# A change to a kernel

A Trainium2 kernel in raw Bass. Each change is traced through the code before it is run; then its result is given, and at the end why.

## The inputs

From the reference program:

~~~python
D_MODEL = 1024
BATCH = 1
SEQ = 512
DEPTH = 1
RET_HEADS = 4
RET_DK = 128
RET_DV = 128
RET_WIDTH = RET_HEADS * RET_DV
RET_CHUNK = 128
ROPE_BASE = 10000.0
DIFF_HEADS = 4
DIFF_DK = 64
DIFF_DV = 128
DIFF_WIDTH = DIFF_HEADS * DIFF_DV
Q_BLOCK = 128
MIX_WIDTH = RET_WIDTH + DIFF_WIDTH
COL_SIZES = (RET_HEADS * RET_DK, RET_HEADS * RET_DK, RET_WIDTH, RET_WIDTH,
             DIFF_HEADS * 2 * DIFF_DK, DIFF_HEADS * 2 * DIFF_DK, DIFF_WIDTH)
IN_COLS = sum(COL_SIZES)
COL_SPLITS = tuple(int(s) for s in np.cumsum(COL_SIZES)[:-1])
PEER_HEADS = 8
PEER_N_KEYS = 128
PEER_N_EXPERTS = PEER_N_KEYS * PEER_N_KEYS
PEER_D_QUERY = 256
PEER_D_HALF = PEER_D_QUERY // 2
PEER_TOPK = 16
PEER_TOKEN_CHUNK = 128
DEEPNORM_ALPHA = (2.0 * DEPTH) ** 0.25
DEEPNORM_BETA = (8.0 * DEPTH) ** -0.25
LN_EPS = 1e-5
kernel_name = "hymba_retnet_diffattn_peer_deepnorm"
_drawn_inputs = setup_inputs
def setup_inputs(seed: int = 0) -> dict:
    key = jax.random.key(seed)
    ks = jax.random.split(key, 24)
    nrm = lambda k, shape, s: jax.random.normal(k, shape, jnp.float32) * s
    L = DEPTH
    beta = DEEPNORM_BETA
    col_scale = jnp.concatenate([
        jnp.full((COL_SIZES[0] + COL_SIZES[1],), 1.0),
        jnp.full((COL_SIZES[2],), beta),
        jnp.full((COL_SIZES[3] + COL_SIZES[4] + COL_SIZES[5],), 1.0),
        jnp.full((COL_SIZES[6],), beta),
    ]).astype(jnp.float32)
    w_in = nrm(ks[1], (L, D_MODEL, IN_COLS), D_MODEL ** -0.5) * col_scale
    return {
        "x": nrm(ks[0], (BATCH, SEQ, D_MODEL), 1.0),
        "w_in": w_in,
        "ret_gn_g": 1.0 + nrm(ks[2], (L, RET_WIDTH), 0.02),
        "ret_gn_b": nrm(ks[3], (L, RET_WIDTH), 0.02),
        "diff_lambda_q1": nrm(ks[4], (L, DIFF_DK), 0.1),
        "diff_lambda_k1": nrm(ks[5], (L, DIFF_DK), 0.1),
        "diff_lambda_q2": nrm(ks[6], (L, DIFF_DK), 0.1),
        "diff_lambda_k2": nrm(ks[7], (L, DIFF_DK), 0.1),
        "diff_subln_g": 1.0 + nrm(ks[8], (L, DIFF_WIDTH), 0.02),
        "w_out": nrm(ks[9], (L, MIX_WIDTH, D_MODEL), MIX_WIDTH ** -0.5 * beta),
        "ln1_g": 1.0 + nrm(ks[10], (L, D_MODEL), 0.02),
        "ln1_b": nrm(ks[11], (L, D_MODEL), 0.02),
        "peer_w_query": nrm(ks[12], (L, D_MODEL, PEER_HEADS * PEER_D_QUERY), D_MODEL ** -0.5),
        "peer_sub_keys": nrm(ks[13], (L, PEER_HEADS, 2, PEER_N_KEYS, PEER_D_HALF), PEER_D_HALF ** -0.5),
        "peer_u": nrm(ks[14], (L, PEER_N_EXPERTS, D_MODEL), D_MODEL ** -0.5),
        "peer_v": nrm(ks[15], (L, PEER_N_EXPERTS, D_MODEL), beta),
        "ln2_g": 1.0 + nrm(ks[16], (L, D_MODEL), 0.02),
        "ln2_b": nrm(ks[17], (L, D_MODEL), 0.02),
    }
def setup_inputs(seed=0):
    import zlib
    import numpy as np
    out = dict(_drawn_inputs(seed))
    spreads = {}
    factors = {'ret_gn_g': 3.17, 'ret_gn_b': 3.066, 'diff_subln_g': 2.763, 'ln2_g': 2.856, 'ln2_b': 2.874}
    for name, (base, spread) in spreads.items():
        noise = np.random.default_rng([zlib.crc32(name.encode()), seed]).standard_normal(out[name].shape)
        drawn = base * np.exp(spread * noise) if base else spread * noise
        out[name] = __import__('jax').numpy.asarray(drawn.astype(out[name].dtype))
    for name, factor in factors.items():
        out[name] = (out[name] * factor).astype(out[name].dtype)
    return out
~~~

## The kernel

This version passes the check below. Parts that the changes do not touch are left out, as marked.

~~~python
import concourse.bass as bass
from concourse import mybir
from contextlib import ExitStack
fp32 = mybir.dt.float32
i32 = mybir.dt.int32
u32 = mybir.dt.uint32
ALU = mybir.AluOpType
ACT = mybir.ActivationFunctionType
AX = mybir.AxisListType
P = 128
S = 512
D = 1024
KD = D // P
NB = S // P
H = 4
HW = 512
DK = 64
HC = 16
PH = 8
TOPK = 16
E = PH * TOPK
ALPHA = 2.0 ** 0.25
LAMBDA_INIT = 0.8 - 0.6
EPS = 1e-5
LOWEST = -3.0e38
MASKED = -1.0e30
WAVES = [[0], [1, 2, 3]]
NW = 2
RING = 8
HALF = RING // 2
LAG = 40
U_GROUPS = E // RING
V_GROUPS = (E - LAG) // RING
MIXED = (NB - 1) * E // HALF
TAIL = LAG // RING
AT_V, AT_MIXED = U_GROUPS, U_GROUPS + V_GROUPS
AT_TAIL = AT_MIXED + MIXED
QUARTER = E // 4
PERIOD = QUARTER // HALF
PE_SLOTS = [3, 5, 7]
DVE_SLOT = 1
DVE_TAIL = [r for r in range(RING) if r not in PE_SLOTS]
RQ, RK, RV, RG, DQ, DKK, DV = range(7)
WIN, WOUT, WQ = 7, 2, 4
PER_WAVE = WIN + WOUT + WQ
def proj_fills():
    out = []
    for w, blocks in enumerate(WAVES):
        for g in range(WIN):
            if g in (DQ, DKK):
                out += [(w, g, h, "act") for h in (range(H) if w else [None])]
            else:
                out += [(w, g, b, "dve" if g in (RQ, RK, RG) else "act") for b in blocks]
    return out
FILLS = proj_fills()
def takes(n, who):
    return sum(f[3] == who for f in FILLS[:n])
def rots(n):
    return sum(f[1] in (RQ, RK) for f in FILLS[:n])
def gates(n):
    return sum(f[1] == RG for f in FILLS[:n])
def tiles_before(b):
    return b * (b + 1) // 2
def turn_of(b):
    return (b * E - (E - LAG)) // HALF
def build(nc, x, xT, w_in, ret_gn_g, ret_gn_b, lq1, lk1, lq2, lk2, subln_g, w_out, ln1_g, ln1_b,
          w_query, keysT, peer_u, peer_v, ln2_g, ln2_b, decay, rope, ident_in, mask_in, decay_far, out):
    ctx = ExitStack()
    with ctx:
        def sb(name, shape, dt=fp32):
            return ctx.enter_context(nc.sbuf_tensor(name, shape, dt))
        def sem(name):
            return ctx.enter_context(nc.semaphore(name))
# ... lines 74 to 88 left out
        ident = sb("ident", [P, P])
        mask = sb("mask", [P, P])
        ring = sb("ring", [P, RING, D])
# ... lines 92 to 111 left out
        gate = sb("gate", [P, NB * E])
        diag = sb("diag", [P, 2, len(PE_SLOTS), P])
# ... lines 114 to 129 left out
        W = ctx.enter_context(nc.psum_tensor("W", [P, 4, HW], fp32))
        X = ctx.enter_context(nc.psum_tensor("X", [P, D], fp32))
        ACC = ctx.enter_context(nc.psum_tensor("ACC", [P, D], fp32))
# ... lines 133 to 143 left out
        row_landed = [sem(f"row_landed{i}") for i in range(RING)]
# ... lines 145 to 170 left out
        diag_ready = sem("diag_ready")
        lam_exp_ready = sem("lam_exp_ready")
        diag_tick = sem("diag_slot_checked")
# ... lines 174 to 182 left out
        slot_used = [sem(f"slot_used{i}") for i in range(RING)]
        weights_ready = sem("weights_ready")
        low_added = sem("low_added")
        sum_read = sem("sum_read")
# ... lines 187 to 193 left out
        def wslot(w, i):
            n = w * PER_WAVE + i
            return n % NW, 16 * (n // NW + 1)
        @block.sync
        def _(sp):
            def wait_used(w, i):
                if i < WIN:
                    sp.wait_ge(proj_ready, sum(f[:2] <= (w, i) for f in FILLS))
                elif i < WIN + WOUT:
                    sp.wait_ge(mixer_ready, 2 * WAVES[w][-1] + i - WIN + 1)
                else:
                    s = i - WIN - WOUT
                    sp.wait_ge(query_ready, (4 + 4 * (s + 1)) if w else s + 1)
            def load_w(w, i):
                n = w * PER_WAVE + i
                if n >= NW:
                    wait_used(*divmod(n - NW, PER_WAVE))
                if i < WIN:
                    src = w_in[:, i * HW:(i + 1) * HW]
                elif i < WIN + WOUT:
                    src = w_out[:, (i - WIN) * HW:(i - WIN + 1) * HW]
                else:
                    j = i - WIN - WOUT
                    src = w_query[:, j * HW:(j + 1) * HW]
                src = src.rearrange("(k p) n -> p k n", p=P)
                sp.dma_start(wt[:, n % NW, :, :], src).then_inc(w_landed[n % NW], 16)
            xT_k = xT.rearrange("(k p) t -> p k t", p=P)
            x_b = x.rearrange("(b p) d -> p b d", p=P)
            sp.dma_start(actT[:, :, 0:P], xT_k[:, :, 0:P]).then_inc(xT_landed, 16)
            load_w(0, 0)
            sp.dma_start(rp[:], rope.rearrange("c (b p) n -> p c b n", p=P)).then_inc(rope_landed, 16)
            sp.dma_start(ident[:], ident_in).then_inc(rope_landed, 16)
            for i in range(1, WIN):
                load_w(0, i)
            for i, v in enumerate((lq1, lk1, lq2, lk2)):
                sp.dma_start(lam_in[:, i, :], v.partition_broadcast(P)).then_inc(lam_landed, 16)
            sp.dma_start(mask[:], mask_in).then_inc(tabs_landed, 16)
            sp.dma_start(dec[:], decay).then_inc(tabs_landed, 16)
            for i, v in enumerate((ret_gn_g, ret_gn_b, subln_g)):
                sp.dma_start(gn[:, i, :], v.partition_broadcast(P)).then_inc(tabs_landed, 16)
            load_w(0, WIN)
            sp.dma_start(xs[:, 0, :], x_b[:, 0, :]).then_inc(x_landed, 16)
            load_w(0, WIN + 1)
            for i, v in enumerate((ln1_g, ln1_b)):
                sp.dma_start(lng[:, i, :], v.partition_broadcast(P)).then_inc(ln1_landed, 16)
            sp.dma_start(keys[:], keysT).then_inc(keys_landed, 16)
            load_w(0, WIN + WOUT)
            sp.dma_start(actT[:, :, P:S], xT_k[:, :, P:S]).then_inc(xT_rest_landed, 16)
            load_w(0, WIN + WOUT + 1)
            sp.dma_start(xs[:, 1:NB, :], x_b[:, 1:NB, :]).then_inc(x_rest_landed, 16)
            for i in range(WIN + WOUT + 2, PER_WAVE):
                load_w(0, i)
            for i in range(PER_WAVE):
                load_w(1, i)
            sp.wait_ge(x1_ready, NB)
            for i, v in enumerate((ln2_g, ln2_b)):
                sp.dma_start(lng[:, i, :], v.partition_broadcast(P)).then_inc(ln2_landed, 16)
            for b in range(NB):
                sp.wait_ge(block_done, b + 1)
                sp.dma_start(out[b * P:(b + 1) * P, :], xs[:, b, :]).then_inc(stored, 16)
            sp.wait_ge(stored, 16 * NB)
        @block.gpsimd
        def _(pool):
            nc.gpsimd.iota(iota_i[:], pattern=[[1, TOPK]], base=0, channel_multiplier=0).then_inc(iota_ready, 1)
            for r in range(RING):
                nc.gpsimd.sem_inc(slot_used[r], 1)
            def fetch(table, r, half, c, n):
                pool.wait_ge(slot_used[r], n + 1)
                nc.gpsimd.sem_inc(staged_tick, 1)
                pool.indirect_dma_start(
                    out=ring[:, r, :], out_offset=None, in_=table,
                    in_offset=bass.IndirectOffsetOnAxis(ap=stage[:, half, c:c + 1], axis=0),
                ).then_inc(row_landed[r], 16)
            def one_table(table, first, n, half, staged_before):
                nc.gpsimd.tensor_copy(stage[:, half, :], idx[:, bass.ds(first, RING)]).then_inc(staged, 1)
                pool.wait_ge(staged, staged_before + 1)
                for r in range(RING):
                    fetch(table, r, half, r, n)
            def both_tables(first_u, first_v, n, half, staged_before):
                nc.gpsimd.tensor_copy(stage[:, half, 0:HALF], idx[:, bass.ds(first_u, HALF)]).then_inc(staged, 1)
                nc.gpsimd.tensor_copy(stage[:, half, HALF:RING], idx[:, bass.ds(first_v, HALF)]).then_inc(staged, 1)
                pool.wait_ge(staged, staged_before + 2)
                for r in range(RING):
                    fetch(peer_v if r % 2 else peer_u, r, half, r // 2 + HALF * (r % 2), n)
            per = QUARTER // RING
            with pool.Fori(0, 4) as quarter:
                pool.wait_ge(experts_ready, quarter + 1)
                for j in range(per):
                    n = quarter * per + j
                    one_table(peer_u, quarter * QUARTER + j * RING, n, j % 2, n)
            for i in range(V_GROUPS):
                n = AT_V + i
                one_table(peer_v, i * RING, n, n % 2, n)
            with pool.Fori(0, MIXED // PERIOD) as quarter:
                pool.wait_ge(experts_ready, quarter + 5)
                for j in range(PERIOD):
                    both_tables(quarter * QUARTER + (E + j * HALF), quarter * QUARTER + (E - LAG + j * HALF),
                                quarter * PERIOD + (AT_MIXED + j), (AT_MIXED + j) % 2,
                                quarter * (2 * PERIOD) + (AT_MIXED + 2 * j))
            for i in range(TAIL):
                n = AT_TAIL + i
                one_table(peer_v, NB * E - LAG + i * RING, n, n % 2, AT_MIXED + 2 * MIXED + i)
        @block.tensor
        def _(pe):
            fill = [0]
            def turn(n):
                pe.wait_ge(rot_ready, n + 1)
                if n:
                    pe.wait_ge(rot_taken, n)
                for h in range(H):
                    last = nc.tensor.transpose(W[:, 3, h * P:(h + 1) * P], work[:, h * P:(h + 1) * P], ident[:])
                last.then_inc(rot_turned, 1)
            def project(w, blocks):
                toks = slice(blocks[0] * P, (blocks[-1] + 1) * P)
                n_tok = len(blocks) * P
                turned = 0
                for g in range(WIN):
                    slot, landed = wslot(w, g)
                    pe.wait_ge(w_landed[slot], landed)
                    wide_tile = g in (DQ, DKK)
                    parts = (range(H) if w else [None]) if wide_tile else blocks
                    for part in parts:
                        n = fill[0]
                        assert FILLS[n][:3] == (w, g, part)
                        if n >= 3:
                            who = FILLS[n - 3][3]
                            pe.wait_ge(proj_taken_act if who == "act" else proj_taken_dve, takes(n - 2, who))
                        bank = W[:, n % 3, :]
                        if not wide_tile:
                            for k in range(KD):
                                last = nc.tensor.matmul(bank, actT[:, k, part * P:(part + 1) * P],
                                                        wt[:, slot, k, :], start=(k == 0), stop=(k == KD - 1))
                        else:
                            for h in (range(H) if part is None else [part]):
                                at = h * P if part is None else 0
                                for k in range(KD):
                                    last = nc.tensor.matmul(bank[:, at:at + n_tok], wt[:, slot, k, h * P:(h + 1) * P],
                                                            actT[:, k, toks], start=(k == 0), stop=(k == KD - 1))
                        last.then_inc(proj_ready, 1)
                        fill[0] += 1
                        if n and FILLS[n - 1][0] == w and FILLS[n - 1][1] in (RQ, RK):
                            turn(rots(n) - 1)
                return
            def retention(w, b):
                q = b - WAVES[w][0]
                for jb in range(b + 1):
                    n = tiles_before(b) + jb
                    if jb < 2:
                        if b in (0, 1):
                            pe.wait_ge(proj_taken_act, takes(fill[0], "act"))
                            pe.wait_ge(proj_taken_dve, takes(fill[0], "dve"))
                            pe.wait_ge(rot_taken, rots(fill[0]))
# ... lines 346 to 361 left out
            def diff(w, b):
                q = b - WAVES[w][0]
                keys_n = (b + 1) * P
                def score(h):
                    if h:
                        pe.wait_ge(exps_ready, H * b + h)
                    for c in range(2):
                        last = nc.tensor.matmul(W[:, c, 0:keys_n], dqT[c * DK:(c + 1) * DK, h, q * P:(q + 1) * P],
                                                dkT[c * DK:(c + 1) * DK, h, 0:keys_n], start=True, stop=True)
                    last.then_inc(diff_scored, 1)
                score(0)
                for h in range(H):
                    if h < H - 1:
                        score(h + 1)
                    n = H * b + h
                    pe.wait_ge(a_ready, n + 1)
                    if n and h:
                        pe.wait_ge(a_taken, n)
                    for kb in range(b + 1):
                        last = nc.tensor.transpose(W[:, 3, kb * P:(kb + 1) * P], probs[:, 0, kb * P:(kb + 1) * P], ident[:])
                    last.then_inc(a_turned, 1)
                    pe.wait_ge(a_taken, n + 1)
# ... lines 384 to 389 left out
            def mixer_out(w, b):
                pe.wait_ge(mix_ready, b + 1)
                for half in range(2):
                    for k in range(4):
                        c = 4 * half + k
                        last = nc.tensor.transpose(W[:, half, k * P:(k + 1) * P], work[:, c * P:(c + 1) * P], ident[:])
                    last.then_inc(mix_turned, 1)
                pe.wait_ge(mix_taken, 2 * (b + 1))
                for half in range(2):
                    slot, landed = wslot(w, WIN + half)
                    pe.wait_ge(w_landed[slot], landed)
                    for k in range(KD):
                        last = nc.tensor.matmul(W[:, 2 + half, :], mixT[:, k, :], wt[:, slot, k, :],
                                                start=(k == 0), stop=(k == KD - 1))
                    last.then_inc(mixer_ready, 1)
                pe.wait_ge(x1_ready, b + 1)
                for half in range(2):
                    for k in range(4):
                        c = 4 * half + k
                        last = nc.tensor.transpose(W[:, half, k * P:(k + 1) * P], xs[:, b, c * P:(c + 1) * P], ident[:])
                    last.then_inc(x1_turned, 1)
            def query(w, blocks):
                n_tok = len(blocks) * P
                toks = slice(blocks[0] * P, (blocks[-1] + 1) * P)
                pe.wait_ge(x1_taken, 2 * (blocks[-1] + 1))
                pe.wait_ge(keys_landed, 16)
                fq = 16 if w else 4
                for s in range(WQ):
                    slot, landed = wslot(w, WIN + WOUT + s)
                    pe.wait_ge(w_landed[slot], landed)
                    for i in range(4):
                        n = (4 + 4 * s + i) if w else s
                        if (w or i == 0) and n - (4 if w else 0) >= 2:
                            pe.wait_ge(query_taken, n - 1)
                        dst = W[:, 2 + n % 2, 0:n_tok] if w else W[:, 2 + n % 2, i * P:(i + 1) * P]
                        for k in range(KD):
                            last = nc.tensor.matmul(dst, wt[:, slot, k, i * P:(i + 1) * P], actT[:, k, toks],
                                                    start=(k == 0), stop=(k == KD - 1))
                        if w or i == 3:
                            last.then_inc(query_ready, 1)
                    pe.wait_ge(query_taken, (4 + 4 * (s + 1)) if w else s + 1)
                    for j in range(len(blocks)):
                        n = (4 if w else 0) + s * len(blocks) + j
                        if n - (4 if w else 0) >= 2:
                            pe.wait_ge(scores_stored, n - 1)
                        for i in range(4):
                            last = nc.tensor.matmul(W[:, n % 2, i * P:(i + 1) * P], qq[:, i, j * P:(j + 1) * P],
                                                    keys[:, 4 * s + i, :], start=True, stop=True)
                        last.then_inc(keys_scored, 1)
            def add_rows(b):
                def group(n, odd, diags, start=False, stop=False):
                    for m, r in enumerate(PE_SLOTS):
                        pe.wait_ge(row_landed[r], n * 16 + 16)
                        pe.wait_ge(diag_ready, diags + (m + 1))
                        for half in range(2):
                            last = nc.tensor.matmul(
                                ACC[:, half * HW:(half + 1) * HW], diag[:, odd, m, :], ring[:, r, half * HW:(half + 1) * HW],
                                start=start and m == 0, stop=stop and m == len(PE_SLOTS) - 1)
                        last.then_inc(slot_used[r], 1)
                k = len(PE_SLOTS)
                lo = max(turn_of(b), 0)
                hi = turn_of(b + 1) if b < NB - 1 else MIXED + TAIL
                if b:
                    pe.wait_ge(sum_read, b)
                group(AT_MIXED + lo, (AT_MIXED + lo) % 2, lo * k, start=True)
                pairs = (hi - lo - 2) // 2
                with pe.Fori(0, pairs) as i:
                    for j in range(2):
                        at = lo + 1 + j
                        group(i * 2 + (AT_MIXED + at), (AT_MIXED + at) % 2, i * (2 * k) + at * k)
                for at in range(lo + 1 + 2 * pairs, hi):
                    group(AT_MIXED + at, (AT_MIXED + at) % 2, at * k, stop=at == hi - 1)
            pe.wait_ge(xT_landed, 16)
            pe.wait_ge(rope_landed, 32)
            for w, blocks in enumerate(WAVES):
                if w:
                    pe.wait_ge(scores_stored, 4)
                    pe.wait_ge(xT_rest_landed, 16)
                project(w, blocks)
                for b in blocks:
                    retention(w, b)
                    diff(w, b)
                    mixer_out(w, b)
                query(w, blocks)
            for b in range(NB):
                add_rows(b)
        @block.scalar
        def _(act):
            fill = [0]
            def take_rotated(w):
                n = rotated[0]
                f = [f for f in FILLS if f[1] in (RQ, RK)][n]
                act.wait_ge(rot_turned, n + 1)
                b = f[2]
                q = b - WAVES[w][0]
                dst = qT[:, :, q * P:(q + 1) * P] if f[1] == RQ else kT[:, :, b * P:(b + 1) * P]
                nc.scalar.activation(dst, W[:, 3, :].rearrange("p (h t) -> p h t", h=H), ACT.Copy).then_inc(rot_taken, 1)
                rotated[0] += 1
            rotated = [0]
            def project(w, blocks):
                n_tok = len(blocks) * P
                toks = slice(blocks[0] * P, (blocks[-1] + 1) * P)
                for f in [f for f in FILLS if f[0] == w]:
                    n = fill[0]
                    g, part = f[1], f[2]
                    bank = W[:, n % 3, :]
                    if g == RG:
                        act.wait_ge(proj_ready, n + 1)
                        act.wait_ge(rot_ready, rots(n))
                        act.wait_ge(proj_taken_dve, takes(n, "dve"))
                        nc.scalar.activation(work[:, HW:2 * HW], bank, ACT.Tanh, scale=0.5).then_inc(tanh_ready, 1)
                    elif g not in (RQ, RK):
                        act.wait_ge(proj_ready, n + 1)
                        if g == RV:
                            dst, src = rv[:, part, :], bank
                        elif g == DV:
                            dst, src = dv[:, part, :], bank
                        elif part is None:
                            src = bank.rearrange("p (h t) -> p h t", h=H)
                            dst = dqT[:, :, 0:P] if g == DQ else dkT[:, :, 0:P]
                        else:
                            src = bank[:, 0:n_tok]
                            dst = dqT[:, part, :] if g == DQ else dkT[:, part, toks]
                        nc.scalar.activation(dst, src, ACT.Copy).then_inc(proj_taken_act, 1)
                    fill[0] += 1
                    if n and FILLS[n - 1][0] == w and FILLS[n - 1][1] in (RQ, RK):
                        take_rotated(w)
            def attention(w, b):
                keys_n = (b + 1) * P
                for h in range(H):
                    n = H * b + h
                    act.wait_ge(max_ready, n + 1)
                    if h:
                        act.wait_ge(a_turned, n)
                    for c in range(2):
                        last = nc.scalar.activation(probs[:, c, 0:keys_n], W[:, c, 0:keys_n], ACT.Exp,
                                                    bias=nmax[:, c:c + 1], scale=DK ** -0.5, accum_out=zsum[:, c:c + 1])
                    last.then_inc(exps_ready, 1)
                    act.wait_ge(a_turned, n + 1)
                    nc.scalar.activation(aT[:, 0:keys_n], W[:, 3, 0:keys_n], ACT.Copy).then_inc(a_taken, 1)
                act.wait_ge(diff_mixed, b + 1)
                for h in range(H):
                    last = nc.scalar.activation(probs[:, 1, h * P:(h + 1) * P], W[:, 2, h * P:(h + 1) * P], ACT.Square,
                                                accum_out=ssq[:, h:h + 1])
                last.then_inc(squares_ready, 1)
                for half in range(2):
                    act.wait_ge(mix_turned, 2 * b + half + 1)
                    nc.scalar.activation(mixT[:, 4 * half:4 * half + 4, :],
                                         W[:, half, :].rearrange("p (k t) -> p k t", k=4), ACT.Copy).then_inc(mix_taken, 1)
                for half in range(2):
                    act.wait_ge(x1_turned, 2 * b + half + 1)
                    nc.scalar.activation(actT[:, 4 * half:4 * half + 4, b * P:(b + 1) * P],
                                         W[:, half, :].rearrange("p (k t) -> p k t", k=4), ACT.Copy).then_inc(x1_taken, 1)
            def query(w, blocks):
                n_tok = len(blocks) * P
                for n in range(4, 20) if w else range(4):
                    act.wait_ge(query_ready, n + 1)
                    if w and n % 4 == 0 and n > 4:
                        act.wait_ge(keys_scored, 4 + (n // 4 - 1) * 3)
                    if not w and n:
                        act.wait_ge(keys_scored, n)
                    src = W[:, 2 + n % 2, :]
                    if w:
                        dst, src = qq[:, n % 4, 0:n_tok], src[:, 0:n_tok]
                    else:
                        dst, src = qq[:, :, 0:P], src.rearrange("p (i t) -> p i t", i=4)
                    nc.scalar.activation(dst, src, ACT.Copy).then_inc(query_taken, 1)
                    if not w or n % 4 == 3:
                        s = n // 4 - 1 if w else n
                        for j, b in enumerate(blocks):
                            m = (4 + 3 * s if w else s) + j
                            act.wait_ge(keys_scored, m + 1)
                            nc.scalar.activation(scores[b][:, s * HW:(s + 1) * HW], W[:, m % 2, :],
                                                 ACT.Copy).then_inc(scores_stored, 1)
            def token_to_psum(b):
                act.wait_ge(x1_ready, b + 1)
                if b:
                    last_dot(b * 4 - 1)
                for half in range(2):
                    last = nc.scalar.activation(X[:, half * HW:(half + 1) * HW], xs[:, b, half * HW:(half + 1) * HW],
                                                ACT.Copy)
                last.then_inc(token_in_psum, 1)
            def last_dot(q):
                if q < 4:
                    act.wait_ge(slot_used[RING - 1], (q + 1) * QUARTER // RING + 1)
                else:
                    act.wait_ge(slot_used[RING - 2], AT_MIXED + (q - 3) * PERIOD + 1)
            def gelu(lo, hi):
                cols = slice(lo * QUARTER, hi * QUARTER)
                act.wait_ge(experts_ready, hi)
                nc.scalar.activation(gate[:, cols], gate[:, cols], ACT.Exp).then_inc(gate_exp_ready, 1)
                last_dot(hi - 1)
                nc.scalar.activation(hid[:, cols], hid[:, cols], ACT.Gelu).then_inc(gelu_ready, 1)
            def diagonals(n, odd, weight):
                for m, r in enumerate(PE_SLOTS):
                    act.wait_ge(slot_used[r], n)
                    nc.scalar.sem_inc(diag_tick, 1)
                    nc.scalar.activation(diag[:, odd, m, :], ident[:], ACT.Copy,
                                         scale=gate[:, bass.ds(weight(r), 1)]).then_inc(diag_ready, 1)
            def mixed_diagonals(lo, hi):
                per = 2 if hi > lo + 1 else 1
                with act.Fori(0, (hi - lo) // per) as i:
                    for j in range(per):
                        at = lo + j
                        diagonals(i * per + (AT_MIXED + at), (AT_MIXED + at) % 2,
                                  lambda r: i * (per * HALF) + (E - LAG + at * HALF + r // 2))
            project(0, WAVES[0])
            act.wait_ge(lam_dots_ready, 1)
            nc.scalar.activation(lam[:, 2:4], lam[:, 0:2], ACT.Exp).then_inc(lam_exp_ready, 1)
            attention(0, 0)
            token_to_psum(0)
            query(0, WAVES[0])
            project(1, WAVES[1])
            attention(1, 1)
            gelu(0, 4)
            token_to_psum(1)
            attention(1, 2)
            attention(1, 3)
            query(1, WAVES[1])
            for q in range(4, 4 * NB):
                first = (q - 4) * PERIOD
                if q == 4:
                    act.wait_ge(weights_ready, 1)
                elif q % 4 == 0:
                    token_to_psum(q // 4)
                mixed_diagonals(first, first + 1)
                if q > 4:
                    gelu(q - 1, q)
                mixed_diagonals(first + 1, first + 2)
                if q > 4:
                    act.wait_ge(weights_ready, q - 3)
                mixed_diagonals(first + 2, first + PERIOD)
            gelu(4 * NB - 1, 4 * NB)
            for i in range(TAIL):
                if i == 1:
                    act.wait_ge(weights_ready, 4 * NB - 3)
                diagonals(AT_TAIL + i, (AT_TAIL + i) % 2, lambda r: NB * E - LAG + i * RING + r)
        @block.vector
        def _(dve):
            steps = [0]
            def link(ins):
                steps[0] += 1
                ins.then_inc(dve_step, 1)
                dve.wait_ge(dve_step, steps[0])
            def links(made):
                for ins in made:
                    steps[0] += 1
                    ins.then_inc(dve_step, 1)
                dve.wait_ge(dve_step, steps[0])
            TT = nc.vector.tensor_tensor
            TS = nc.vector.tensor_scalar
            STT = nc.vector.scalar_tensor_tensor
            def dot(r, n, e):
                dve.wait_ge(row_landed[r], n * 16 + 16)
                STT(out=ring[:, r, :], in0=ring[:, r, :], scalar=1.0, in1=X[:], op0=ALU.mult, op1=ALU.mult,
                    accum_out=hid[:, bass.ds(e, 1)]).then_inc(slot_used[r], 1)
            def dots(lo, hi):
                if lo == 0:
                    dve.wait_ge(token_in_psum, 1)
                def group(i, rows):
                    for r in rows:
                        dot(r, i, i * RING + r)
                by_halves(lo, hi, range(RING), group)
            def by_halves(lo, hi, rows, group):
                if lo % 2 == 0 and hi - lo >= 8:
                    with dve.Fori(0, (hi - lo) // 2) as i:
                        group(i + lo // 2, rows)
                    lo = hi - (hi - lo) % 2
                for k in range(lo, hi):
                    group(k // 2, [r for r in rows if r // HALF == k % 2])
            def add_halves(b, r, n, e, added, last_slot, last_count):
                w = gate[:, bass.ds(e, 1)]
                dve.wait_ge(row_landed[r], n * 16 + 16)
                if not (isinstance(added, int) and added == 0):
                    dve.wait_ge(low_added, added)
                STT(out=xs[:, b, 0:HW], in0=ring[:, r, 0:HW], scalar=w, in1=xs[:, b, 0:HW],
                    op0=ALU.mult, op1=ALU.add).then_inc(low_added, 1)
                dve.wait_ge(slot_used[last_slot], last_count)
                STT(out=xs[:, b, HW:D], in0=ring[:, r, HW:D], scalar=w, in1=xs[:, b, HW:D],
                    op0=ALU.mult, op1=ALU.add).then_inc(slot_used[r], 1)
            def sums(lo, hi):
                def group(i, rows):
                    for r in rows:
                        n = i + AT_V
                        add_halves(0, r, n, i * RING + r, i * RING + r,
                                   (r - 1) % RING, n + 2 if r else n + 1)
                by_halves(lo, hi, range(RING), group)
            def mixed(b, lo, hi):
                with dve.Fori(0, hi - lo) as i:
                    n = i + (AT_MIXED + lo)
                    for r in range(0, DVE_SLOT, 2):
                        dot(r, n, i * HALF + (E + lo * HALF + r // 2))
                    r = DVE_SLOT
                    dve.wait_ge(row_landed[r], n * 16 + 16)
                    dve.wait_ge(slot_used[r], n + 1)
                    STT(out=xs[:, b, :], in0=ring[:, r, :], scalar=gate[:, bass.ds(i * HALF + (E - LAG + lo * HALF + r // 2), 1)],
                        in1=xs[:, b, :], op0=ALU.mult, op1=ALU.add).then_inc(slot_used[r], 1)
                    for r in range(DVE_SLOT + 1, RING, 2):
                        dot(r, n, i * HALF + (E + lo * HALF + r // 2))
            def tail(lo, hi):
                for i in range(lo, hi):
                    n = AT_TAIL + i
                    for m, r in enumerate(DVE_TAIL):
                        last = DVE_TAIL[m - 1] if m or i else DVE_SLOT
                        added = V_GROUPS * RING + i * len(DVE_TAIL) + m
                        add_halves(NB - 1, r, n, NB * E - LAG + i * RING + r, added, last, n + 2 if m else n + 1)
            def weights(lo, hi):
                cols = slice(lo * QUARTER, hi * QUARTER)
                calls = max(hi - 3, 1)
                dve.wait_ge(gate_exp_ready, calls)
                heads = (hi - lo) * 2
                g = gate[:, cols].rearrange("p (h k) -> p h k", h=heads)
                link(nc.vector.reduce_sum(gsum[:, 0:heads], g, AX.X))
                link(nc.vector.reciprocal(gsum[:, 0:heads], gsum[:, 0:heads]))
                link(TT(out=g, in0=g, in1=gsum[:, 0:heads].unsqueeze(2).to_broadcast([P, heads, TOPK]), op=ALU.mult))
                dve.wait_ge(gelu_ready, calls)
                TT(out=gate[:, cols], in0=gate[:, cols], in1=hid[:, cols], op=ALU.mult).then_inc(weights_ready, 1)
                dve.wait_ge(weights_ready, calls)
            def residual(b):
                link(TS(xs[:, b, :], xs[:, b, :], ALPHA, None, ALU.mult))
# ... lines 710 to 717 left out
            def normalise(b, src, gain_bias):
# ... lines 719 to 723 left out
                link(TT(out=xs[:, b, :], in0=xs[:, b, :], in1=gain_bias[:, 0, :], op=ALU.mult))
                return TT(out=xs[:, b, :], in0=xs[:, b, :], in1=gain_bias[:, 1, :], op=ALU.add)
            def join_sums(b):
                if b < NB - 1:
                    n, slots = AT_MIXED + turn_of(b + 1), (DVE_SLOT, PE_SLOTS[-1])
                else:
                    n, slots = AT_TAIL + TAIL, (DVE_TAIL[-1], PE_SLOTS[-1])
                for r in slots:
                    dve.wait_ge(slot_used[r], n + 1)
                TT(out=xs[:, b, :], in0=xs[:, b, :], in1=ACC[:], op=ALU.add).then_inc(sum_read, 1)
                dve.wait_ge(sum_read, b + 1)
            def finish(b):
                dve.wait_ge(ln2_landed, 32)
                normalise(b, xs[:, b, :], lng).then_inc(block_done, 1)
            proj = [f for f in enumerate(FILLS)]
            def rotary(n):
                b = FILLS[n][2]
# ... lines 741 to 760 left out
            def fills_of(w, g):
                return [n for n, f in enumerate(FILLS) if f[0] == w and f[1] == g]
# ... lines 763 to 844 left out
            def best_experts(b, s):
                at = b * E + s * QUARTER
                link(nc.vector.tensor_copy(half_f[:], best_i[:]))
                i_f = half_f[:].rearrange("p (h c) k -> p h c k", c=2)
                onehot = cand[:].rearrange("p (e a) -> p e a", a=TOPK)
                pick = cand[:].rearrange("p (h k a) -> p h k a", h=2, k=TOPK)
                n = 2 * TOPK
                halves = ((ALU.logical_shift_right, 4), (ALU.bitwise_and, 15))
                links([TS(pos_u[:, c, :], top_p[:], arg, None, op) for c, (op, arg) in enumerate(halves)])
                link(nc.vector.tensor_copy(pos_f[:], pos_u[:]))
                for c in range(2):
                    link(TT(out=onehot, in0=pos_f[:, c, :].unsqueeze(2).to_broadcast([P, n, TOPK]),
                            in1=iota_f[:].unsqueeze(1).to_broadcast([P, n, TOPK]), op=ALU.is_equal))
                    link(TT(out=pick, in0=pick, in1=i_f[:, :, c, :].unsqueeze(2).to_broadcast([P, 2, TOPK, TOPK]),
                            op=ALU.mult))
                    link(nc.vector.reduce_sum(sel[:, c, :], onehot, AX.X))
                link(TT(out=gate[:, at:at + n].rearrange("p (h k) -> p h k", h=2), in0=top_v[:],
                        in1=top_v[:, :, 0:1].to_broadcast([P, 2, TOPK]), op=ALU.subtract))
                STT(out=idx[:, at:at + n], in0=sel[:, 0, :], scalar=float(P), in1=sel[:, 1, :],
                    op0=ALU.mult, op1=ALU.add).then_inc(experts_ready, 1)
# ... lines 865 to 938 left out
            best_keys(1, 0)
            sums(17, 19)
            best_pairs()
            sums(19, 21)
            best_experts(1, 0)
            sums(21, 22)
            dve.wait_ge(slot_used[RING - 1], AT_MIXED + 1)
            for q in range(4, 4 * NB):
                b, s = divmod(q + 1, 4)
                first = (q - 4) * PERIOD
                if q % 4 == 0:
                    dve.wait_ge(token_in_psum, q // 4 + 1)
                b_sum = (q * QUARTER - LAG) // E
                mixed(b_sum, first, first + 1)
                if q > 4:
# ... lines 954 to 959 left out
                for i, step in enumerate((lambda: best_keys(b, s), best_pairs, lambda: best_experts(b, s))):
# ... lines 961 to 963 left out
                    if i == 1 and q % 4 == 1:
                        finish(q // 4 - 1)
            dve.wait_ge(slot_used[DVE_SLOT], AT_TAIL + 1)
            tail(0, 1)
            weights(4 * NB - 1, 4 * NB)
# ... lines 969 to 985 left out
INPUTS = ["x", "xT", "w_in", "ret_gn_g", "ret_gn_b", "diff_lambda_q1", "diff_lambda_k1", "diff_lambda_q2",
          "diff_lambda_k2", "diff_subln_g", "w_out", "ln1_g", "ln1_b", "peer_w_query", "keysT", "peer_u",
          "peer_v", "ln2_g", "ln2_b", "decay", "rope", "ident_in", "mask_in"]
def kernel(**inputs):
# ... lines 990 to 999 left out
    for name in INPUTS:
        a = np.ascontiguousarray(given[name])
        arrays[name] = a
        aps.append(nc.dram_tensor(name, a.shape, mybir.dt.from_np(a.dtype), kind="ExternalInput").ap())
    out = nc.dram_tensor("out", (S, D), fp32, kind="ExternalOutput").ap()
# ... lines 1005 to 1008 left out
~~~

## The check

Each version is built for the chip and then run in the instruction-level simulator with its race detector on. The run must end, and the outputs must be finite and agree with the reference within bounds. A version can fail by a data race, a semaphore race, a deadlock, NaN or inf, wrong values, a read of memory that it has not written, or a refusal by the build. The simulator fills memory that was never written with NaN and refuses most reads of bytes that still belong to an earlier tile.

## Change 1, to the kernel above

~~~diff
--- before.py
+++ after.py
@@ -35,11 +35,14 @@
 TAIL = LAG // RING
 AT_V, AT_MIXED = U_GROUPS, U_GROUPS + V_GROUPS
 AT_TAIL = AT_MIXED + MIXED
+BESIDE_MIXER = [1, 1, 1, 1, 1, 3]
+BESIDE_QUERY = [0, 1, 1, 0] + [1] * 12
+PE_BESIDE = 2 * sum(BESIDE_MIXER) + sum(BESIDE_QUERY)
 QUARTER = E // 4
 PERIOD = QUARTER // HALF
 PE_SLOTS = [3, 5, 7]
 DVE_SLOT = 1
-DVE_TAIL = [r for r in range(RING) if r not in PE_SLOTS]
+DVE_SLOTS = [r for r in range(RING) if r not in PE_SLOTS]
 RQ, RK, RV, RG, DQ, DKK, DV = range(7)
 WIN, WOUT, WQ = 7, 2, 4
 PER_WAVE = WIN + WOUT + WQ
@@ -61,6 +64,14 @@
     return sum(f[1] == RG for f in FILLS[:n])
 def tiles_before(b):
     return b * (b + 1) // 2
+def beside_mixer(b, step):
+    before = (b - 2) * sum(BESIDE_MIXER) + sum(BESIDE_MIXER[:step])
+    return range(before, before + BESIDE_MIXER[step]) if b > 1 else []
+def beside_query(t):
+    before = 2 * sum(BESIDE_MIXER) + sum(BESIDE_QUERY[:t])
+    return range(before, before + BESIDE_QUERY[t])
+def pe_slots(k):
+    return [r for r in PE_SLOTS if r // HALF == k % 2]
 def turn_of(b):
     return (b * E - (E - LAG)) // HALF
 def build(nc, x, xT, w_in, ret_gn_g, ret_gn_b, lq1, lk1, lq2, lk2, subln_g, w_out, ln1_g, ln1_b,
@@ -296,6 +307,34 @@
         @block.tensor
         def _(pe):
             fill = [0]
+            def add_rows(n, odd, diags, slots=PE_SLOTS, start=False, stop=False):
+                for r in slots:
+                    m = PE_SLOTS.index(r)
+                    pe.wait_ge(row_landed[r], n * 16 + 16)
+                    pe.wait_ge(diag_ready, diags + (m + 1))
+                    for half in range(2):
+                        last = nc.tensor.matmul(
+                            ACC[:, half * HW:(half + 1) * HW], diag[:, odd, m, :], ring[:, r, half * HW:(half + 1) * HW],
+                            start=start and m == 0, stop=stop and m == len(PE_SLOTS) - 1)
+                    last.then_inc(slot_used[r], 1)
+            def beside(halves):
+                for k in halves:
+                    add_rows(AT_V + k // 2, (AT_V + k // 2) % 2, k // 2 * len(PE_SLOTS), pe_slots(k), start=k < 2)
+            def add_block(b):
+                lo = AT_MIXED + turn_of(b) if b else AT_V + PE_BESIDE // 2
+                hi = AT_MIXED + turn_of(b + 1) if b < NB - 1 else AT_TAIL + TAIL
+                made = len(PE_SLOTS)
+                if b:
+                    pe.wait_ge(sum_read, b)
+                    add_rows(lo, lo % 2, (lo - AT_V) * made, start=True)
+                    lo += 1
+                pairs = (hi - lo - 1) // 2
+                with pe.Fori(0, pairs) as i:
+                    for j in range(2):
+                        n = lo + j
+                        add_rows(i * 2 + n, n % 2, i * (2 * made) + (n - AT_V) * made)
+                for n in range(lo + 2 * pairs, hi):
+                    add_rows(n, n % 2, (n - AT_V) * made, stop=n == hi - 1)
             def turn(n):
                 pe.wait_ge(rot_ready, n + 1)
                 if n:
@@ -373,6 +412,7 @@
                 for h in range(H):
                     if h < H - 1:
                         score(h + 1)
+                    beside(beside_mixer(b, 1 + h))
                     n = H * b + h
                     pe.wait_ge(a_ready, n + 1)
                     if n and h:
@@ -402,6 +442,7 @@
                         last = nc.tensor.matmul(W[:, 2 + half, :], mixT[:, k, :], wt[:, slot, k, :],
                                                 start=(k == 0), stop=(k == KD - 1))
                     last.then_inc(mixer_ready, 1)
+                beside(beside_mixer(b, 1 + H))
                 pe.wait_ge(x1_ready, b + 1)
                 for half in range(2):
                     for k in range(4):
@@ -427,6 +468,8 @@
                                                     start=(k == 0), stop=(k == KD - 1))
                         if w or i == 3:
                             last.then_inc(query_ready, 1)
+                        if w and i < 3:
+                            beside(beside_query(4 * s + i))
                     pe.wait_ge(query_taken, (4 + 4 * (s + 1)) if w else s + 1)
                     for j in range(len(blocks)):
                         n = (4 if w else 0) + s * len(blocks) + j
@@ -436,29 +479,8 @@
                             last = nc.tensor.matmul(W[:, n % 2, i * P:(i + 1) * P], qq[:, i, j * P:(j + 1) * P],
                                                     keys[:, 4 * s + i, :], start=True, stop=True)
                         last.then_inc(keys_scored, 1)
-            def add_rows(b):
-                def group(n, odd, diags, start=False, stop=False):
-                    for m, r in enumerate(PE_SLOTS):
-                        pe.wait_ge(row_landed[r], n * 16 + 16)
-                        pe.wait_ge(diag_ready, diags + (m + 1))
-                        for half in range(2):
-                            last = nc.tensor.matmul(
-                                ACC[:, half * HW:(half + 1) * HW], diag[:, odd, m, :], ring[:, r, half * HW:(half + 1) * HW],
-                                start=start and m == 0, stop=stop and m == len(PE_SLOTS) - 1)
-                        last.then_inc(slot_used[r], 1)
-                k = len(PE_SLOTS)
-                lo = max(turn_of(b), 0)
-                hi = turn_of(b + 1) if b < NB - 1 else MIXED + TAIL
-                if b:
-                    pe.wait_ge(sum_read, b)
-                group(AT_MIXED + lo, (AT_MIXED + lo) % 2, lo * k, start=True)
-                pairs = (hi - lo - 2) // 2
-                with pe.Fori(0, pairs) as i:
-                    for j in range(2):
-                        at = lo + 1 + j
-                        group(i * 2 + (AT_MIXED + at), (AT_MIXED + at) % 2, i * (2 * k) + at * k)
-                for at in range(lo + 1 + 2 * pairs, hi):
-                    group(AT_MIXED + at, (AT_MIXED + at) % 2, at * k, stop=at == hi - 1)
+                    if w:
+                        beside(beside_query(4 * s + 3))
             pe.wait_ge(xT_landed, 16)
             pe.wait_ge(rope_landed, 32)
             for w, blocks in enumerate(WAVES):
@@ -468,11 +490,12 @@
                 project(w, blocks)
                 for b in blocks:
                     retention(w, b)
+                    beside(beside_mixer(b, 0))
                     diff(w, b)
                     mixer_out(w, b)
                 query(w, blocks)
             for b in range(NB):
-                add_rows(b)
+                add_block(b)
         @block.scalar
         def _(act):
             fill = [0]
@@ -514,8 +537,32 @@
                     fill[0] += 1
                     if n and FILLS[n - 1][0] == w and FILLS[n - 1][1] in (RQ, RK):
                         take_rotated(w)
+            def diagonals(n, odd, weight, slots=PE_SLOTS):
+                for r in slots:
+                    m = PE_SLOTS.index(r)
+                    act.wait_ge(slot_used[r], n)
+                    nc.scalar.sem_inc(diag_tick, 1)
+                    nc.scalar.activation(diag[:, odd, m, :], ident[:], ACT.Copy,
+                                         scale=gate[:, bass.ds(weight(r), 1)]).then_inc(diag_ready, 1)
+            def beside(halves):
+                for k in halves:
+                    n = AT_V + k // 2
+                    if n < AT_MIXED:
+                        diagonals(n, n % 2, lambda r: (n - AT_V) * RING + r, pe_slots(k))
+                    else:
+                        diagonals(n, n % 2, lambda r: E - LAG + (n - AT_MIXED) * HALF + r // 2, pe_slots(k))
+            def mixed_diagonals(lo, hi):
+                per = 2 if hi > lo + 1 else 1
+                with act.Fori(0, (hi - lo) // per) as i:
+                    for j in range(per):
+                        at = lo + j
+                        diagonals(i * per + (AT_MIXED + at), (AT_MIXED + at) % 2,
+                                  lambda r: i * (per * HALF) + (E - LAG + at * HALF + r // 2))
             def attention(w, b):
                 keys_n = (b + 1) * P
+                if b == 2:
+                    act.wait_ge(weights_ready, 1)
+                beside(beside_mixer(b, 0))
                 for h in range(H):
                     n = H * b + h
                     act.wait_ge(max_ready, n + 1)
@@ -525,6 +572,7 @@
                         last = nc.scalar.activation(probs[:, c, 0:keys_n], W[:, c, 0:keys_n], ACT.Exp,
                                                     bias=nmax[:, c:c + 1], scale=DK ** -0.5, accum_out=zsum[:, c:c + 1])
                     last.then_inc(exps_ready, 1)
+                    beside(beside_mixer(b, 1 + h))
                     act.wait_ge(a_turned, n + 1)
                     nc.scalar.activation(aT[:, 0:keys_n], W[:, 3, 0:keys_n], ACT.Copy).then_inc(a_taken, 1)
                 act.wait_ge(diff_mixed, b + 1)
@@ -532,6 +580,7 @@
                     last = nc.scalar.activation(probs[:, 1, h * P:(h + 1) * P], W[:, 2, h * P:(h + 1) * P], ACT.Square,
                                                 accum_out=ssq[:, h:h + 1])
                 last.then_inc(squares_ready, 1)
+                beside(beside_mixer(b, 1 + H))
                 for half in range(2):
                     act.wait_ge(mix_turned, 2 * b + half + 1)
                     nc.scalar.activation(mixT[:, 4 * half:4 * half + 4, :],
@@ -554,6 +603,8 @@
                     else:
                         dst, src = qq[:, :, 0:P], src.rearrange("p (i t) -> p i t", i=4)
                     nc.scalar.activation(dst, src, ACT.Copy).then_inc(query_taken, 1)
+                    if w:
+                        beside(beside_query(n - 4))
                     if not w or n % 4 == 3:
                         s = n // 4 - 1 if w else n
                         for j, b in enumerate(blocks):
@@ -580,19 +631,6 @@
                 nc.scalar.activation(gate[:, cols], gate[:, cols], ACT.Exp).then_inc(gate_exp_ready, 1)
                 last_dot(hi - 1)
                 nc.scalar.activation(hid[:, cols], hid[:, cols], ACT.Gelu).then_inc(gelu_ready, 1)
-            def diagonals(n, odd, weight):
-                for m, r in enumerate(PE_SLOTS):
-                    act.wait_ge(slot_used[r], n)
-                    nc.scalar.sem_inc(diag_tick, 1)
-                    nc.scalar.activation(diag[:, odd, m, :], ident[:], ACT.Copy,
-                                         scale=gate[:, bass.ds(weight(r), 1)]).then_inc(diag_ready, 1)
-            def mixed_diagonals(lo, hi):
-                per = 2 if hi > lo + 1 else 1
-                with act.Fori(0, (hi - lo) // per) as i:
-                    for j in range(per):
-                        at = lo + j
-                        diagonals(i * per + (AT_MIXED + at), (AT_MIXED + at) % 2,
-                                  lambda r: i * (per * HALF) + (E - LAG + at * HALF + r // 2))
             project(0, WAVES[0])
             act.wait_ge(lam_dots_ready, 1)
             nc.scalar.activation(lam[:, 2:4], lam[:, 0:2], ACT.Exp).then_inc(lam_exp_ready, 1)
@@ -609,15 +647,14 @@
             for q in range(4, 4 * NB):
                 first = (q - 4) * PERIOD
                 if q == 4:
-                    act.wait_ge(weights_ready, 1)
-                elif q % 4 == 0:
+                    mixed_diagonals(PE_BESIDE // 2 - V_GROUPS, PERIOD)
+                    continue
+                if q % 4 == 0:
                     token_to_psum(q // 4)
                 mixed_diagonals(first, first + 1)
-                if q > 4:
-                    gelu(q - 1, q)
+                gelu(q - 1, q)
                 mixed_diagonals(first + 1, first + 2)
-                if q > 4:
-                    act.wait_ge(weights_ready, q - 3)
+                act.wait_ge(weights_ready, q - 3)
                 mixed_diagonals(first + 2, first + PERIOD)
             gelu(4 * NB - 1, 4 * NB)
             for i in range(TAIL):
@@ -671,9 +708,10 @@
                 def group(i, rows):
                     for r in rows:
                         n = i + AT_V
-                        add_halves(0, r, n, i * RING + r, i * RING + r,
-                                   (r - 1) % RING, n + 2 if r else n + 1)
-                by_halves(lo, hi, range(RING), group)
+                        m = DVE_SLOTS.index(r)
+                        add_halves(0, r, n, i * RING + r, i * len(DVE_SLOTS) + m,
+                                   DVE_SLOTS[m - 1], n + 2 if m else n + 1)
+                by_halves(lo, hi, DVE_SLOTS, group)
             def mixed(b, lo, hi):
                 with dve.Fori(0, hi - lo) as i:
                     n = i + (AT_MIXED + lo)
@@ -689,9 +727,9 @@
             def tail(lo, hi):
                 for i in range(lo, hi):
                     n = AT_TAIL + i
-                    for m, r in enumerate(DVE_TAIL):
-                        last = DVE_TAIL[m - 1] if m or i else DVE_SLOT
-                        added = V_GROUPS * RING + i * len(DVE_TAIL) + m
+                    for m, r in enumerate(DVE_SLOTS):
+                        last = DVE_SLOTS[m - 1] if m or i else DVE_SLOT
+                        added = (V_GROUPS + i) * len(DVE_SLOTS) + m
                         add_halves(NB - 1, r, n, NB * E - LAG + i * RING + r, added, last, n + 2 if m else n + 1)
             def weights(lo, hi):
                 cols = slice(lo * QUARTER, hi * QUARTER)
@@ -727,7 +765,7 @@
                 if b < NB - 1:
                     n, slots = AT_MIXED + turn_of(b + 1), (DVE_SLOT, PE_SLOTS[-1])
                 else:
-                    n, slots = AT_TAIL + TAIL, (DVE_TAIL[-1], PE_SLOTS[-1])
+                    n, slots = AT_TAIL + TAIL, (DVE_SLOTS[-1], PE_SLOTS[-1])
                 for r in slots:
                     dve.wait_ge(slot_used[r], n + 1)
                 TT(out=xs[:, b, :], in0=xs[:, b, :], in1=ACC[:], op=ALU.add).then_inc(sum_read, 1)
@@ -942,7 +980,7 @@
             sums(19, 21)
             best_experts(1, 0)
             sums(21, 22)
-            dve.wait_ge(slot_used[RING - 1], AT_MIXED + 1)
+            dve.wait_ge(slot_used[DVE_SLOTS[-1]], AT_MIXED + 1)
             for q in range(4, 4 * NB):
                 b, s = divmod(q + 1, 4)
                 first = (q - 4) * PERIOD
~~~

### Trace

1. Hunks in order.
 - Constants: `BESIDE_MIXER` and `BESIDE_QUERY` are added, with `PE_BESIDE` = 2*8 + 14 = 30. `DVE_TAIL` becomes `DVE_SLOTS` = [0,1,2,4,6].
 - Helpers: `beside_mixer`, `beside_query` and `pe_slots` number half groups.
 - PE: `add_rows`, `beside` and `add_block` touch ACC, `diag`, `ring`, `row_landed`, `diag_ready` and `slot_used`. `beside` calls go into `diff`, `mixer_out`, `query` and after `retention`. The old `add_rows` goes.
 - ACT: `diagonals` gains `slots`, and `beside` calls enter `attention` and `query`. The wait on `weights_ready` 1 moves to b == 2. At q == 4 only turns 4 to 7 remain.
 - DVE: `sums` walks `DVE_SLOTS`, `tail` is renumbered, and the wait before the q loop moves from slot 7 to slot 6.

2. Numbers: AT_V=16, AT_MIXED=27, AT_TAIL=123, MIXED=96, TAIL=5, V_GROUPS=11. Half k is group 16+k//2. Even k gives slot 3 and odd k gives slots 5 and 7. Mixer b=2 takes halves 0..7 and b=3 takes 8..15. Query t=1 takes 16, t=2 takes 17, and t=4..15 take 18..29. No half is skipped, and the last, 29, ends group 30.

3. Does ACC accumulate correctly? `start=k < 2` with `start and m == 0` fires only for k=0, slot 3, once per ACC bank. Half 1 has m=1,2, so no start. Other matmuls between them write W. By the Trainium skill's PSUM page, a starting matmul clears bits only in its own bank and quadrants, so W's starts leave ACC's partial sum alone.

4. `add_block(0)`: lo=16+15=31, hi=27+10=37, pairs=(37-31-1)//2=2. The loop covers 31..34, then 35 and 36, with stop at 36. Block 1: start at 37, loop 38..67 (15 pairs), 68 last. Block 3: start at 101, loop 102..125, then 126 and 127. Parity `n % 2` is constant under `i * 2`. Group 31 waits for diag_ready (31-16)*3+1 = 46.

5. Does ACT make the same diagonals in the same order? Halves 0..29 give 15*3=45. `mixed_diagonals(PE_BESIDE // 2 - V_GROUPS, PERIOD)` is (4, 8), groups 31..34, so the 46th is group 31 slot 3. q=5 begins at group 35. Counts agree.

6. Are the weights right? V groups read gate column (n-16)*8+r, as `one_table(peer_v, i * RING, ...)` places them. For n=27, slot 3, the column is 88+1=89. The pool uses c = 1+HALF, expert E-LAG+1 = 89. The last beside column is 88+3*4+3=103, inside block 0, which `weights_ready` 1 covers. Group 36 reaches 127, still before `act.wait_ge(weights_ready, q - 3)` = 2 at q=5, whose next group 37 starts at 128.

7. Can a diagonal be overwritten while PE reads it? `act.wait_ge(slot_used[r], n)`: one initial count plus n-1 uses means group n-2 is finished. For n=18 that is PE's group 16, same parity. For n=16 it needs dots 0..14, which `last_dot(3)` already required. This wait closes it.

8. `sums`: `low_added` before group i, place m is i*5+m, since exactly five adds run per group. The even half carries m=0,1,2 and the odd half m=3,4. The high half waits on `DVE_SLOTS[m - 1]` with n+2; for m=0 it is slot 6 with n+1. Group 16 gives slot_used[6]>=17, the last dot. After 11 groups the count is 55, and `tail` starts at (11+0)*5 = 55. Good.

9. The wait before q=4: slot 6 at 28 is the last high-half add of group 26, now DVE's last V row. Its low add was issued just before it, and DVE is strict FIFO. Does issue order suffice for the later read of xs? The Trainium skill warns that a tail can be read stale with no wait and that one intervening DVE operation removes it. Here the high add intervenes and is waited for. Slot 1 in `mixed` then waits slot_used[1]>=n+1, each previous add.

10. `slot_used` for slots 3, 5, 7: DVE dots 0..15, PE afterwards. A PE increment for group 16 follows row_landed, which follows the pool's wait for 17. So increments by different engines are chained. `last_dot(3)` waits 17, met only by the dot. `join_sums(0)` waits slots 1 and 7 at 38, PE's group 36.

11. Cross waits PE and ACT. PE half 1+h comes after `score(h + 1)`, and ACT makes its diagonal after `exps_ready` h, which PE does not hold. ACT half k needs PE half k-4. Step 5 for b=2 makes 5,6,7, needing 1,2,3, all done before `mixer_out`; for b=3, 13..15 need 9..11. In the query, ACT makes t=4s+3 before storing scores, with the same slack of four. PE scores first, then adds.

12. Cross waits with pool and DVE. The pool fetches slots in order, so PE half k needs DVE half k-2, and DVE half 2g+1 needs PE halves up to 2g-1. At the query: PE 18 (t=4) needs DVE 16, and 19 needs 17, after `best_keys(1, 0)`, whose scores come from s=0, before t=4. DVE 20 needs PE 17, at t=2. DVE 21 needs PE 18 and 19. PE 22 (t=8) is group 27: the pool needs `experts_ready` 5, from `best_experts(1, 0)`, after DVE half 20. DVE does not need PE past t=5 for that. Closed.

13. PE 24 (t=10) needs slots 0..2 of group 27 from `mixed(b_sum, 0, 1)`, which needs PE 20 and 21. PE 29 (t=15) needs DVE through group 29. These turns fall in q=4, beside `best_keys(1, 1)`, whose scores were stored before t=8. The inner lines of that loop are left out.

14. Mixer stage: PE half 7 before `x1_ready` 3 needs DVE half 5, and PE 15 needs DVE 13. ACT at b == 2 waits `weights_ready` 1 before its exps. Is `weights(0, 4)` issued before DVE waits for those exps? The DVE order there is left out (865 to 938). Its inputs are ready: `gelu(0, 4)` comes before `attention(1, 2)`. Printed lines show 17 halves done before `sums(17, 19)`, consistent with 8 per block plus one. No cycle is shown.

15. Banks: W 4, X 2, ACC 2 make eight. ACC is touched earlier now. Printed uses in diff, mixer and query are all W; retention is partly left out and nothing is guessed. The operands are the same fp32 `diag` and `ring` in SBUF, legal for PE.

16. Weighing: counts, parities, weights and flags agree. The riskiest new access is ACC accumulation interleaved with attention, fed by diagonals rebuilt on ACT. It is closed by `act.wait_ge(slot_used[r], n)` and `pe.wait_ge(diag_ready, diags + (m + 1))`. The remaining risk is a cycle with the unprinted DVE order, so a pass is forecast, with deadlock as the alternative.

Verdict before the run: it passes the check (chance of passing: 77 in 100).

### Result

The version passed the check.

## Why change 1 passed

A near version failed with a data race:

~~~text
RaceCondition: Single-core race (core 0)
READ(ring) without proper synchronization with prior op WRITE(ring) that updates row_landed3 to 512, but this READ only waited on row_landed3 >= 496. The prior op is SDMA packets on SWDGE queue 0 (qPoolDynamic) engines 0,1,2,3,4,5,6,7,8,9,10,11,12,13,14,15 (#251 on engine 0).
Prior Instruction I-1105 :  PL DMACopy out=[dt.float32@ring_set+3072:[[8192, 128], [1, 1024]]] in=[dt.float32@peer_v_set:[[1024, 16384], [1, 1024]], dt.int32@stage_set+13:[[16, 128], [1, 1]], R[Pool_last_index_1103]] queue=qPoolDynamic mode=Copy oob_is_err=True cce_op=AluOpType.bypass single_packet=False ant_dge_precooked=False  update:S[row_landed3]+=16
[cut]
~~~

From that version to this one:

~~~diff
--- before.py
+++ after.py
@@ -37,5 +37,5 @@
 AT_TAIL = AT_MIXED + MIXED
 BESIDE_MIXER = [1, 1, 1, 1, 1, 3]
-BESIDE_QUERY = [0, 1, 1, 0] + [1] * 11 + [0]
+BESIDE_QUERY = [0, 1, 1, 0] + [1] * 12
 PE_BESIDE = 2 * sum(BESIDE_MIXER) + sum(BESIDE_QUERY)
 QUARTER = E // 4
~~~

`beside` covers half groups, while `add_block(0)` and `mixed_diagonals(PE_BESIDE // 2 - V_GROUPS, PERIOD)` resume at whole groups. The code therefore needs `PE_BESIDE` even. `BESIDE_QUERY = [0, 1, 1, 0] + [1] * 12` gives 14, so `PE_BESIDE` is 30. Halves 0 to 29 finish groups 16 to 30, and PE resumes at 31, where `row_landed[3]` must reach 31*16+16 = 512. ACT resumes at turn 4, also group 31.

The near version ends its list in `[0]`: the sum is 13 and `PE_BESIDE` is 29. Half 28 already consumes slot 3 of group 30 and increments `slot_used[3]`, which lets Pool refill that slot. `lo = ... AT_V + PE_BESIDE // 2` is then 16+14 = 30, so group 30 is begun again from slot 3. That visit waits only for 30*16+16 = 496, while the named DMA, group 31's row, takes `row_landed3` to 512. Its index `stage_set+13` fits: half 1, column 5, which is `r // 2 + HALF * (r % 2)` for slot 3.

The message does not name the reader; it is likely PE's repeated matmul in `add_block(0)`. The repeated visit would also add slot 3 twice for group 30. The wrong sum and any chip run are not run.

The trace in hindsight. The forecast was right. Steps 2, 4 and 5 decided it: half 29 "ends group 30", `add_block(0)` starts at 31, and 15*3 = 45 diagonals precede group 31. 

Step 14 rested on left-out DVE lines and inferred 17 earlier halves from the arguments of `sums(17,19)`. Step 13 left the inner lines of the q loop open. The pass settles in the simulator that these orders contain no deadlock. Step 16 called the ACC accumulation fed by the rebuilt diagonals riskiest, while the near run broke at the handover from halves to whole groups, which the earlier steps had already closed.

To carry over. When a change processes leading work in half groups and a later loop resumes at `count // 2`, check that the count is even and that producer and consumer resume at the same group; an odd count revisits a slot whose release has already allowed a refill.
